# Rescheduling of the adaLN modulation tiles: wider pair spacing, and eight tiles per layer moved into the gap after the output projection, six of them held in the idle branch buffer

A Trainium2 kernel in raw Bass, reviewed for correctness before it was run.

## The reference

~~~python
import jax, jax.numpy as jnp
from jax import lax
import numpy as np
D_MODEL = 1024
BATCH = 1
SEQ = 512
DEPTH = 2
DEC_BATCH = 8
DEC_SEQ = 1
PAST_LEN = 4096
PAGE_SIZE = 128
CHUNK = 128
A_GROUPS = 4
D_A = D_MODEL // 2
A_GROUP_DIM = D_A // A_GROUPS
D_B = D_MODEL // 2
CONV_B_WIDTH = 3
D_C = D_MODEL // 2
CONV_C_WIDTH = 31
N_BRANCHES = 3
D_BR = D_MODEL // 2
D_IN = 2 * D_A + 3 * D_B + 2 * D_C + N_BRANCHES * D_MODEL
N_KEYS = 128
N_EXPERTS = N_KEYS * N_KEYS
PEER_HEADS = 8
PEER_TOPK = 16
D_KEY = 256
D_KEY_HALF = D_KEY // 2
PEER_BLOCK = 128
EPS = 1e-6
kernel_name = "gated_branch_chunkmlp_shortconv_conformer_peer_decode"
def rmsnorm(x, g):
    xf = x.astype(jnp.float32)
    y = xf * lax.rsqrt(jnp.mean(xf * xf, axis=-1, keepdims=True) + EPS)
    return (y * g.astype(jnp.float32)).astype(x.dtype)
def layernorm(x, g, b):
    xf = x.astype(jnp.float32)
    mu = jnp.mean(xf, axis=-1, keepdims=True)
    var = jnp.mean(jnp.square(xf - mu), axis=-1, keepdims=True)
    y = (xf - mu) * lax.rsqrt(var + EPS)
    return (y * g.astype(jnp.float32) + b.astype(jnp.float32)).astype(x.dtype)
def causal_dwconv(hist, z, w):
    width, ch = w.shape
    zz = jnp.concatenate([hist.astype(z.dtype), z], axis=1)
    y = lax.conv_general_dilated(zz, w[:, None, :].astype(z.dtype), window_strides=(1,), padding='VALID',
                                 dimension_numbers=('NWC', 'WIO', 'NWC'), feature_group_count=ch)
    return y, zz[:, -(width - 1):]
def chunk_spatial_gate(u, v, w_s, b_s):
    bsz, t, _ = v.shape
    pad = (-t) % CHUNK
    vp = jnp.pad(v, ((0, 0), (0, pad), (0, 0)))
    nc = vp.shape[1] // CHUNK
    vc = vp.reshape(bsz, nc, CHUNK, A_GROUPS, A_GROUP_DIM)
    mask = jnp.tril(jnp.ones((CHUNK, CHUNK), dtype=bool))
    w = jnp.where(mask[None], w_s, jnp.zeros_like(w_s)).astype(v.dtype)
    mixed = jnp.einsum('gts,bcsgd->bctgd', w, vc) + jnp.transpose(b_s).astype(v.dtype)[None, None, :, :, None]
    mixed = mixed.reshape(bsz, nc * CHUNK, D_A)[:, :t]
    return u * mixed
def peer(h, w_query, sub_keys, expert_u, expert_v):
    bsz, t, d = h.shape
    xf = h.reshape(bsz * t, d)
    n = xf.shape[0]
    pad = (-n) % PEER_BLOCK
    blocks = jnp.pad(xf, ((0, pad), (0, 0))).reshape(-1, PEER_BLOCK, d)
    def one_block(xb):
        q = (xb @ w_query).reshape(PEER_BLOCK, PEER_HEADS, 2, D_KEY_HALF)
        s = jnp.einsum('thpk,hpnk->thpn', q, sub_keys).astype(jnp.float32)
        s_top, i_top = lax.top_k(s, PEER_TOPK)
        cand = s_top[:, :, 0, :, None] + s_top[:, :, 1, None, :]
        cand_idx = i_top[:, :, 0, :, None] * N_KEYS + i_top[:, :, 1, None, :]
        cand = cand.reshape(PEER_BLOCK, PEER_HEADS, PEER_TOPK * PEER_TOPK)
        cand_idx = cand_idx.reshape(PEER_BLOCK, PEER_HEADS, PEER_TOPK * PEER_TOPK)
        best, pos = lax.top_k(cand, PEER_TOPK)
        idx = jnp.take_along_axis(cand_idx, pos, axis=-1)
        g = jax.nn.softmax(best, axis=-1)
        u = expert_u[idx]
        v = expert_v[idx]
        a = jax.nn.gelu(jnp.einsum('td,thkd->thk', xb, u))
        return jnp.einsum('thk,thkd->td', (g * a.astype(jnp.float32)).astype(v.dtype), v)
    out = lax.map(one_block, blocks).reshape(-1, d)[:n]
    return out.reshape(bsz, t, d).astype(h.dtype)
def trunk_layer(x, c, hist_b, hist_c, norm_g, ada_w, ada_b, w_in, ln_a_g, ln_a_b, w_spatial, b_spatial,
                conv_b_w, conv_c_w, conv_c_b, ln_c_g, ln_c_b, w_branch, w_out,
                peer_w_query, peer_sub_keys, peer_u, peer_v):
    bsz, t, d = x.shape
    mod = (jax.nn.silu(c) @ ada_w + ada_b)[:, None, :]
    shift1, scale1, gate1, shift2, scale2, gate2 = jnp.split(mod, 6, axis=-1)
    h = rmsnorm(x, norm_g[0]) * (1.0 + scale1) + shift1
    z = h @ w_in
    sizes = [D_A, D_A, D_B, D_B, D_B, D_C, D_C]
    cuts = [int(s) for s in np.cumsum(sizes)]
    ua, va, hb, bb, cb, ac, gc, zg = jnp.split(z, cuts, axis=-1)
    ua = jax.nn.gelu(ua)
    va = layernorm(jax.nn.gelu(va), ln_a_g, ln_a_b)
    ya = chunk_spatial_gate(ua, va, w_spatial, b_spatial)
    conv_in_b = cb * hb
    conv_out_b, new_hist_b = causal_dwconv(hist_b, conv_in_b, conv_b_w)
    yb = bb * conv_out_b
    glu = ac * jax.nn.sigmoid(gc)
    conv_out_c, new_hist_c = causal_dwconv(hist_c, glu, conv_c_w)
    yc = jax.nn.silu(layernorm(conv_out_c + conv_c_b, ln_c_g, ln_c_b))
    gates = jax.nn.sigmoid(zg).reshape(bsz, t, N_BRANCHES, d)
    merged = (gates[:, :, 0] * (ya @ w_branch[0]) + gates[:, :, 1] * (yb @ w_branch[1])
              + gates[:, :, 2] * (yc @ w_branch[2]))
    x = x + gate1 * (merged @ w_out)
    h2 = rmsnorm(x, norm_g[1]) * (1.0 + scale2) + shift2
    x = x + gate2 * peer(h2, peer_w_query, peer_sub_keys, peer_u, peer_v)
    return x, va, new_hist_b, new_hist_c
def setup_inputs(seed: int = 0) -> dict:
    key = jax.random.key(seed)
    ks = jax.random.split(key, 30)
    f32 = jnp.float32
    nrm = lambda k, shape, s: jax.random.normal(k, shape, f32) * s
    return {
        "x_prompt": nrm(ks[0], (BATCH, SEQ, D_MODEL), 1.0),
        "x_sample": nrm(ks[1], (DEC_BATCH, DEC_SEQ, D_MODEL), 1.0),
        "c_prompt": nrm(ks[2], (BATCH, D_MODEL), 1.0),
        "c_sample": nrm(ks[3], (DEC_BATCH, D_MODEL), 1.0),
        "state_conv_b": nrm(ks[4], (DEPTH, DEC_BATCH, CONV_B_WIDTH - 1, D_B), 0.5),
        "state_conv_c": nrm(ks[5], (DEPTH, DEC_BATCH, CONV_C_WIDTH - 1, D_C), 0.5),
        "norm_g": 1.0 + nrm(ks[6], (DEPTH, 2, D_MODEL), 0.1),
        "final_g": 1.0 + nrm(ks[7], (D_MODEL,), 0.1),
        "ada_w": nrm(ks[8], (DEPTH, D_MODEL, 6 * D_MODEL), 0.5 * D_MODEL ** -0.5),
        "ada_b": nrm(ks[9], (DEPTH, 6 * D_MODEL), 0.05),
        "w_in": nrm(ks[10], (DEPTH, D_MODEL, D_IN), D_MODEL ** -0.5),
        "ln_a_g": 1.0 + nrm(ks[11], (DEPTH, D_A), 0.1),
        "ln_a_b": nrm(ks[12], (DEPTH, D_A), 0.1),
        "w_spatial": nrm(ks[13], (DEPTH, A_GROUPS, CHUNK, CHUNK), CHUNK ** -0.5),
        "b_spatial": 1.0 + nrm(ks[14], (DEPTH, A_GROUPS, CHUNK), 0.1),
        "conv_b_w": nrm(ks[15], (DEPTH, CONV_B_WIDTH, D_B), CONV_B_WIDTH ** -0.5),
        "conv_c_w": nrm(ks[16], (DEPTH, CONV_C_WIDTH, D_C), CONV_C_WIDTH ** -0.5),
        "conv_c_b": nrm(ks[17], (DEPTH, D_C), 0.1),
        "ln_c_g": 1.0 + nrm(ks[18], (DEPTH, D_C), 0.1),
        "ln_c_b": nrm(ks[19], (DEPTH, D_C), 0.1),
        "w_branch": nrm(ks[20], (DEPTH, N_BRANCHES, D_BR, D_MODEL), D_BR ** -0.5),
        "w_out": nrm(ks[21], (DEPTH, D_MODEL, D_MODEL), D_MODEL ** -0.5),
        "peer_w_query": nrm(ks[22], (DEPTH, D_MODEL, PEER_HEADS * D_KEY), D_MODEL ** -0.5),
        "peer_sub_keys": nrm(ks[23], (DEPTH, PEER_HEADS, 2, N_KEYS, D_KEY_HALF), D_KEY_HALF ** -0.5),
        "peer_u": nrm(ks[24], (DEPTH, N_EXPERTS, D_MODEL), D_MODEL ** -0.5),
        "peer_v": nrm(ks[25], (DEPTH, N_EXPERTS, D_MODEL), PEER_HEADS ** -0.5),
    }
def reference(x_prompt, x_sample, c_prompt, c_sample, state_conv_b, state_conv_c,
              norm_g, final_g, ada_w, ada_b, w_in, ln_a_g, ln_a_b, w_spatial, b_spatial,
              conv_b_w, conv_c_w, conv_c_b, ln_c_g, ln_c_b, w_branch, w_out,
              peer_w_query, peer_sub_keys, peer_u, peer_v):
    bp = x_prompt.shape[0]
    xp, xs = x_prompt, x_sample
    zero_b = jnp.zeros((bp, CONV_B_WIDTH - 1, D_B), x_prompt.dtype)
    zero_c = jnp.zeros((bp, CONV_C_WIDTH - 1, D_C), x_prompt.dtype)
    v_s_list, hb_p_list, hb_s_list, hc_p_list, hc_s_list = [], [], [], [], []
    for l in range(DEPTH):
        lw = (norm_g[l], ada_w[l], ada_b[l], w_in[l], ln_a_g[l], ln_a_b[l], w_spatial[l], b_spatial[l],
              conv_b_w[l], conv_c_w[l], conv_c_b[l], ln_c_g[l], ln_c_b[l], w_branch[l], w_out[l],
              peer_w_query[l], peer_sub_keys[l], peer_u[l], peer_v[l])
        xp, _, hb_p, hc_p = trunk_layer(xp, c_prompt, zero_b, zero_c, *lw)
        xs, v_s, hb_s, hc_s = trunk_layer(xs, c_sample, state_conv_b[l], state_conv_c[l], *lw)
        v_s_list.append(v_s)
        hb_p_list.append(hb_p)
        hb_s_list.append(hb_s)
        hc_p_list.append(hc_p)
        hc_s_list.append(hc_s)
    y_prompt = rmsnorm(xp, final_g)
    y_sample = rmsnorm(xs, final_g)
    new_chunk_v_sample = jnp.stack(v_s_list)
    new_conv_b_prompt = jnp.stack(hb_p_list)
    new_conv_b_sample = jnp.stack(hb_s_list)
    new_conv_c_prompt = jnp.stack(hc_p_list)
    new_conv_c_sample = jnp.stack(hc_s_list)
    return (y_prompt, y_sample, new_chunk_v_sample, new_conv_b_prompt, new_conv_b_sample,
            new_conv_c_prompt, new_conv_c_sample)
_drawn_inputs = setup_inputs
def setup_inputs(seed=0):
    import zlib
    import numpy as np
    out = dict(_drawn_inputs(seed))
    spreads = {}
    factors = {'b_spatial': 2.833, 'ln_c_g': 2.865, 'ln_c_b': 3.403}
    for name, (base, spread) in spreads.items():
        noise = np.random.default_rng([zlib.crc32(name.encode()), seed]).standard_normal(out[name].shape)
        drawn = base * np.exp(spread * noise) if base else spread * noise
        out[name] = __import__('jax').numpy.asarray(drawn.astype(out[name].dtype))
    for name, factor in factors.items():
        out[name] = (out[name] * factor).astype(out[name].dtype)
    return out
~~~

## The kernel before

This version passed the check below.

Parts that the change does not touch are left out, as marked.

~~~python
from contextlib import ExitStack
import concourse.bass as bass
from concourse import mybir
F32 = mybir.dt.float32
F32R = mybir.dt.float32r
U32 = mybir.dt.uint32
ALU = mybir.AluOpType
ACT = mybir.ActivationFunctionType
AX_X = mybir.AxisListType.X
P = 128
D = 1024
KC = D // P
SEQ = 512
NS = 8
T = SEQ + NS
HT = T // 2
H1P = SEQ - HT
NC = 1 + NS
DEPTH = 2
BC = 4
WB, WC = 3, 31
EPS = 1e-6
NMOD = 6 * KC
HEADS, TOPK = 8, 16
HP = 2 * HEADS
NBLK = 128
ND = 392
GT = T - ND
RT_TOK, RT_N = 98, 4
ROUTED = RT_N + 1
PIECES = 11
GS = 7
GB = 28
GBN = ND // GB
NSUB = ND // GS
PICKS = HEADS * TOPK
ROWS = 5
NEG = -3.0e38
T_V, T_U, T_B, T_C, T_BB, T_BR, T_O, T_Q, T_EU, T_ED = 0, 4, 8, 16, 24, 28, 64, 72, 88, 216
NT = T_ED + NBLK
RAW_PER_SLOT = NT // 4
MIX, FIRST_UP = 5, HP // 4
MIXED = MIX * FIRST_UP
def mixed_tile(p):
    i, s = divmod(p, MIX)
    return T_Q + 4 * i + s if s < 4 else T_EU + i
BATCHES = NMOD // 4
FIRST_BATCHES = 2 * KC // 4
FIRST_ORDER = (2, 3, 0, 1)
OWN_PAIRS = (3, 5, 7, 9, 11, 13, T_BB + 1, T_BB + 3, *range(T_BR, T_BR + 16, 2))
GAP_1, GAP_2 = T_V + 1, T_O + KC
NEXT_PAIRS = (*range(T_BR + 25, T_O, 2), T_O, GAP_2)
TILE_STEP = {4 * FIRST_BATCHES + n: (0, w) for n, w in enumerate(w for w in OWN_PAIRS for _ in range(2))}
for _l in range(1, DEPTH):
    TILE_STEP |= {4 * BATCHES * _l + n: (_l - 1, w) for n, w in enumerate(w for w in NEXT_PAIRS for _ in range(2))}
    TILE_STEP |= {4 * BATCHES * _l + 2 * len(NEXT_PAIRS) + n: (_l, w) for n, w in enumerate(
        (GAP_1,) * 4 + tuple(w for w in OWN_PAIRS[0:1] + OWN_PAIRS[3:] for _ in range(2)))}
assert 2 * (len(OWN_PAIRS) + len(NEXT_PAIRS)) == NMOD and sorted(TILE_STEP) == list(range(4 * FIRST_BATCHES, NMOD * DEPTH))
RAW_TILES = [g for g in sorted(TILE_STEP) if TILE_STEP[g][1] != GAP_1]
GROUPS = 4
CW = P // GROUPS
def tiles_at(l, w):
    return [g for g in TILE_STEP if TILE_STEP[g] == (l, w)]
def before(g):
    n = RAW_TILES.index(g)
    return RAW_TILES[n - 2] if n >= 2 else None
def loads_at(l, w):
    return [g for g in RAW_TILES if TILE_STEP[g][0] == l and TILE_STEP.get(before(g)) == (l, w - 1)]
def loads_first(l):
    return [g for g in RAW_TILES if TILE_STEP[g][0] == l and (before(g) is None or TILE_STEP[before(g)][0] < l)]
def batches_at(l, w):
    return [g // 4 for g in tiles_at(l, w) if g % 4 == 3]
M_BR, M_O, M_Q, M_EU, M_ED = 28, 76, 84, 100, 228
NM = M_ED + NBLK
G_BR, G_O, G_Q, G_EU, G_ED = 24, 72, 80, 96, 224
NG = G_ED // 2
G_FROM = FIRST_UP + ROUTED * PIECES
G_ON = G_FROM + 1
G_END = G_ON + NSUB
def sq_groups(j):
    if j == 0:
        return [[*range(KC)]]
    return [[*range(KC - 1)], [KC - 1]] if j % 2 else [[0], [1], [2], [3, 4], [5, 6], [7]]
def sq_sums_by(j, g):
    return sum(len(sq_groups(i)) for i in range(j)) + g + 1
def sq_adds_by(j, g):
    return sum(len(s) > 1 for i in range(j) for s in sq_groups(i)) + sum(len(s) > 1 for s in sq_groups(j)[0:g + 1])
def row_turns(l, k):
    return l * -(-(PICKS - k % ROWS) // ROWS) + (k // ROWS + 1)
BB_TAPS = (4, 6, 6, 6)
BR_TAPS = ((7, 7, 3, 6, 2, 2, 7, 7, 7, 6, 2, 2), (7, 7, 3, 6, 2, 2, 6, 6, 5, 0, 0, 0), (0,) * 12)
SAMPLES_AT = ((0, 4), (0, 5), (0, 10), (0, 11))
assert sum(BB_TAPS) + sum(map(sum, BR_TAPS)) == BC * WC
FIRST_ADD, LAST_ADD = 8, 124
def adds_at(block):
# ... lines 96 to 98 left out
    return range(by(block), by(block + 1))
assert [k for b in range(NBLK) for k in adds_at(b)] == list(range(PICKS))
BATCH = PICKS // 8
AHEAD = BATCH + BATCH // 2
PAR = {}
# ... lines 104 to 109 left out
NPAR = _at
# ... lines 111 to 126 left out
UPDATE_ORDER = (4, 5, 6, 7, 0, 1, 2, 3)
def build(nc, stream, x_t, c_t, final_g, ada_params, params, hist_b, hist_c, sub_keys,
          y_out, v_out, hb_p, hb_s, hc_p, hc_s):
    hidden_dram = nc.dram_tensor("hidden_dram", (P, NBLK, ND), F32).ap()
    gate_dram = nc.dram_tensor("gate_dram", (GBN // 2, P, NBLK // 4, 2, 4 * GB), F32).ap()
    hid_tok = nc.dram_tensor("hid_tok", (P, NBLK, GT), F32).ap()
# ... lines 133 to 135 left out
    with ExitStack() as ctx:
        def sb(stack, name, shape, dt=F32):
            return stack.enter_context(nc.sbuf_tensor(name, shape, dt))
        def sem(name):
            return ctx.enter_context(nc.semaphore(name))
# ... lines 141 to 255 left out
        turned.close()
        third = ExitStack()
        hid_in2 = sb(third, "hid_in2", [P, 4, ND])
        gate_in2 = sb(third, "gate_in2", [P, GBN, 4 * GB])
        third.close()
        peer.close()
        pg = ctx.enter_context(nc.psum_tensor("pg", [P, 2, 2, 512], F32))
        pm = ctx.enter_context(nc.psum_tensor("pm", [P, 4, 512], F32))
        raw_in = [sem(f"raw_in{s}") for s in range(4)]
        cond_in, x_in, fin_in, ada_par_in = sem("cond_in"), sem("x_in"), sem("fin_in"), sem("ada_par_in")
        first_in = [sem(f"first_in{b}") for b in range(FIRST_BATCHES)]
        ada_in = [sem("ada_in0"), sem("ada_in1")]
        gap_in = sem("gap_in")
        par_in = sem("par_in")
        keys_in = sem("keys_in")
        consts = sem("consts")
        passed = sem("passed")
        silu_ready = sem("silu_ready")
        ada_used, ada_row_ready, ada_prod, mod_taken = (sem(n) for n in ("ada_used", "ada_row_ready", "ada_prod", "mod_taken"))
        sq_ready, sq_added, sq_used = sem("sq_ready"), sem("sq_added"), sem("sq_used")
        std_ready, nb_ready, hi_of_nb, a_part = (sem(n) for n in ("std_ready", "nb_ready", "hi_of_nb", "a_part"))
        hi_ready, lo_ready = sem("hi_ready"), sem("lo_ready")
        prod = sem("prod")
        pg_free = [sem("pg_free0"), sem("pg_free1")]
        v_prod, v_gelu, v_stats, v_std, v_ready = (sem(n) for n in ("v_prod", "v_gelu", "v_stats", "v_std", "v_ready"))
# ... lines 281 to 287 left out
        src_ready = sem("src_ready")
        yhi_ready, y_ready = sem("yhi_ready"), sem("y_ready")
        sig_ready, sig_used = sem("sig_ready"), sem("sig_used")
        c_sum, c_cent, c_sq, c_sqsum, c_std, c_norm = (sem(n) for n in ("c_sum", "c_cent", "c_sq", "c_sqsum", "c_std", "c_norm"))
# ... lines 292 to 308 left out
        y_fin, y_done = sem("y_fin"), sem("y_done")
        counts_from_one = [mod_taken, lo_ready, *pg_free, s_prod, s_copied, *hid_out, *g_out, g_free, rt_ready, rt_prod]
        counts_from_two = [g_prod]
        own_act, own_dve, own_pool = sem("own_act"), sem("own_dve"), sem("own_pool")
# ... lines 313 to 319 left out
        def gated_parts(g):
            if g % 2:
                return tuple(t[:, 0:4 * ND].rearrange("p (j t) -> p j t", j=4) for t in (a_hi, a_lo))
            return h_hi0, h_lo0
        def group_in(g):
# ... lines 325 to 328 left out
        def gates_of(n):
            m, k = divmod(n, GB // GS)
            return gate_buf[:, m % 2, :, k * GS:(k + 1) * GS]
        def samples(t):
            return t[:, :].rearrange("p (k t) -> p k t", k=KC)[:, :, SEQ:T]
        first_tiles = [raw[:, :, :, :], *(t[:, 0:4 * KC * P].rearrange("p (s k m) -> p s k m", s=4, k=KC) for t in (
            merged[:, :, :].rearrange("p k t -> p (k t)"), ys[:, :, :, :].rearrange("p b c t -> p (b c t)"))), last_first[:, :, :, :]]
        gap_tiles = [t[:, 0:KC * P].rearrange("p (k m) -> p k m", k=KC) for z in range(2) for t in (
            hid_in01[:, z].rearrange("p j t -> p (j t)"), gate_in01[:, z].rearrange("p b x -> p (b x)"))]
        def square_of(j, n):
            if j == 0:
                return sq[:, n, :] if n < 2 else ys[:, 2, n - 2, :] if n < 6 else glu[:, n - 6, 0:T]
            return sq[:, n, :] if n < 2 else merged[:, n - 2, :]
        def in_gap(g):
            return TILE_STEP.get(g, (0, 0))[1] == GAP_1
        def ada_bank(b):
            if b < FIRST_BATCHES:
                return pg[:, b // 2, b % 2]
            return pg[:, 1, 0] if in_gap(4 * b) else pm[:, 2 + b % 2]
        PARTS = ((0, 0, HT, 0, HT), (1, 0, H1P, HT, SEQ))
        block = ctx.enter_context(nc.Block())
        @block.sync
        def _(sp):
            for count in counts_from_one:
                sp.sem_inc(count, 1)
            for count in counts_from_two:
                sp.sem_inc(count, 2)
            sp.sem_inc(row_used, ROWS)
            sp.dma_start(cond[:, :, :], c_t).then_inc(cond_in, 16)
            for b, n in enumerate(FIRST_ORDER):
                sp.dma_start(first_tiles[b], stream[4 * n:4 * n + 4].rearrange("n p k m -> p n k m")).then_inc(first_in[b], 16)
                if b == 0:
                    sp.dma_start(x[:, :, :], x_t).then_inc(x_in, 16)
                    sp.dma_start(ada_par[:, :, :], ada_params).then_inc(ada_par_in, 16)
            def load(l, r, s):
                sp.dma_start(raw[:, s], stream[bass.ds(l * (NMOD + NT) + r, 1)].rearrange("o p k m -> p (o k) m")
                             ).then_inc(raw_in[s], 16)
            for l in range(DEPTH):
                if l == 0:
                    sp.dma_start(fin_g[:, :], final_g).then_inc(fin_in, 16)
                    sp.wait_ge(ada_used, 4)
                for s in range(4):
                    if l:
                        sp.wait_ge(lo_ready, l * NT + (s - 3) + 1)
                    load(l, NMOD + s, s)
                with sp.Fori(1, T_Q // 4) as i:
                    for s in range(4):
                        sp.wait_ge(lo_ready, l * NT + i * 4 + (s - 3) + 1)
                        load(l, i * 4 + (NMOD + s), s)
                for n in range(T_Q, T_EU + 8):
                    sp.wait_ge(lo_ready, l * NT + (n - 3) + 1)
                    load(l, NMOD + (mixed_tile(n - T_Q) if n < T_Q + MIXED else n), n % 4)
                with sp.Fori(0, NBLK // 4) as i:
                    for s in range(4):
                        sp.wait_ge(lo_ready, l * NT + i * 4 + (T_EU + 8 + s - 3) + 1)
                        load(l, i * 4 + (NMOD + T_EU + 8 + s), s)
                        sp.wait_ge(hid_ready, l * NBLK + i * 4 + (s + 1))
                        sp.dma_start(hidden_dram[:, bass.ds(i * 4 + s, 1), :].rearrange("p o t -> p (o t)"), hid[:, s, 0:ND]).then_inc(hid_out[s], 16)
                        sp.dma_start(hid_tok[:, bass.ds(i * 4 + s, 1), :].rearrange("p o t -> p (o t)"), hid[:, s, ND:T]).then_inc(hid_out[s], 16)
                with sp.Fori((T_ED + 8) // 4, NT // 4) as i:
                    for s in range(4):
                        sp.wait_ge(lo_ready, l * NT + i * 4 + (s - 3) + 1)
                        load(l, i * 4 + (NMOD + s), s)
            for k in range(KC):
# ... lines 393 to 396 left out
        def _(pool):
# ... lines 398 to 416 left out
            for l in range(DEPTH):
# ... lines 418 to 429 left out
                if l == 0:
                    pool.wait_ge(ada_used, 4 * FIRST_BATCHES)
                own.do(pool.memset(cin[:, :, 0:WB - 1], 0.0))
                own.do(pool.memset(glu[:, :, 0:WC - 1], 0.0))
                own.settle()
                pool.sem_inc(trunk_init, 1)
                pool.wait_ge(par_in, (l + 1) * (16 * (1 + 2 * BC)))
                pool.sem_inc(passed, 1)
                w_s = p_("w_s").rearrange("p (g t) -> p g t", g=BC)
                own.do(pool.affine_select(out=w_s, in_=w_s, compare_op=ALU.is_ge, fill=0.0, base=0,
# ... lines 440 to 442 left out
                pool.wait_ge(v_ready, l + 1)
                pool.sem_inc(passed, 1)
                pool.dma_start(v_out[bass.ds(l, 1)].rearrange("o s d -> (o s) d"), v_tok[P - NS:P, 4, :]).then_inc(early_out, 16)
                pool.wait_ge(cin_ready, l + 1)
                pool.sem_inc(passed, 1)
                pool.dma_start(hb_p[bass.ds(l, 1)].rearrange("o p c w -> p (o c) w"), cin[:, :, SEQ:SEQ + WB - 1]).then_inc(early_out, 16)
                for c in range(BC):
                    pool.dma_start(hb_s[bass.ds(l, 1)].rearrange("o p c s w -> p (o c) s w")[:, c], cin_s[:, c, :, 1:WB]).then_inc(early_out, 16)
                pool.wait_ge(glu_ready, l + 1)
                pool.sem_inc(passed, 1)
                pool.dma_start(hc_p[bass.ds(l, 1)].rearrange("o p c w -> p (o c) w"), glu[:, :, SEQ:SEQ + WC - 1]).then_inc(late_out, 16)
                for c in range(BC):
                    pool.dma_start(hc_s[bass.ds(l, 1)].rearrange("o p c s w -> p (o c) s w")[:, c], glu_s[:, c, :, 1:WC]).then_inc(late_out, 16)
                own.restart()
                pool.wait_ge(a_part, (l + 1) * (2 * KC))
                pool.wait_ge(late_out, (l + 1) * (16 * (1 + BC)))
                pool.sem_inc(passed, 1)
                pool.dma_start(keys[:, :, :], sub_keys[bass.ds(l, 1)].rearrange("o p h n -> p (o h) n")).then_inc(keys_in, 16)
                def gather_row(k):
                    pool.wait_ge(row_used, l * PICKS + (k + 1))
                    pool.sem_inc(passed, 1)
                    pool.indirect_dma_start(rows[:, k % ROWS, :], None, rows_v, bass.IndirectOffsetOnAxis(ap=at_v[:, k:k + 1], axis=0)
                                            ).then_inc(row_in[k % ROWS], 16)
                def gather_hidden(k):
                    pool.indirect_dma_start(hid_pick[:, k:k + 1], None, hid_elems, bass.IndirectOffsetOnAxis(ap=at_e[:, k:k + 1], axis=0)
                                            ).then_inc(elem_in[k // BATCH], 16)
                def one_lo(n):
                    pool.wait_ge(one_hi_ready, l * NSUB + (n + 1))
                    g = g_lo[:, n * GS:(n + 1) * GS].unsqueeze(2).to_broadcast([P, GS, P])
                    own.link(pool.tensor_tensor(one_j[:, n % 2, 1], one_j[:, n % 2, 1].bitcast(F32), g, ALU.mult))
                    pool.sem_inc(one_lo_ready, 1)
                pool.wait_ge(at_ready, l + 1)
                pool.sem_inc(passed, 1)
                for k in range(ROWS):
                    gather_row(k)
# ... lines 478 to 480 left out
                for s in range(4):
                    pool.wait_ge(hid_out[s], (l + 1) * (32 * NBLK // 4) + 1)
                pool.sem_inc(passed, 1)
                for k in range(AHEAD):
                    gather_hidden(k)
                for k in range(ROWS, PICKS):
                    gather_row(k)
                    if AHEAD + k - ROWS < PICKS:
                        gather_hidden(AHEAD + k - ROWS)
            pool.wait_ge(early_out, DEPTH * 16 * (2 + BC))
            pool.wait_ge(late_out, DEPTH * 16 * (1 + BC))
        @block.scalar
        def _(act):
# ... lines 494 to 504 left out
            def square(l, base, n):
                k = n if base else UPDATE_ORDER[n]
                if l and base == 0:
                    act.wait_ge(x_upd, (l - 1) * KC + n + 1)
                    if n == 0:
                        act.wait_ge(x_smp, l)
                act.activation(square_of(l * 2 + base, n), x[:, k, :], ACT.Square).then_inc(sq_ready, 1)
            def std(l, base, scale):
                act.wait_ge(sq_used, sq_sums_by(l * 2 + base, len(sq_groups(l * 2 + base)) - 1))
                for h in range(2):
                    act.activation(rstd[:, h * HT:(h + 1) * HT], pm[:, h, 0:HT], ACT.Sqrt, bias=eps_t[:, 0:1], scale=scale).then_inc(std_ready, 1)
            def prepare_roots():
                act.activation(root_of_one[:, 0:1], ones[:, 0:1], ACT.Sqrt)
            def ada_rows(b):
                act.wait_ge(ada_used, 4 * (b + 1))
                if 0 < b < FIRST_BATCHES:
                    act.wait_ge(ada_prod, b)
                own.link(act.copy(ada_row[:, :], ada_bank(b)))
                act.sem_inc(ada_row_ready, 1)
            def load_ada(g):
                layer, n = divmod(g, NMOD)
                act.sem_inc(passed, 1)
                z = RAW_TILES.index(g) % 2
                act.dma_start(ada_raw[:, z], stream[layer * (NMOD + NT) + n]).then_inc(ada_in[z], 16)
            def load_gap(l, n):
                act.sem_inc(passed, 1)
                act.dma_start(gap_tiles[n], stream[l * (NMOD + NT) + 4 * FIRST_BATCHES + n]).then_inc(gap_in, 16)
            def ada_before(l, w):
                for g in loads_at(l, w):
                    act.wait_ge(ada_used, before(g) + 1)
                    load_ada(g)
            def ada_after(l, w):
                for b in batches_at(l, w):
                    ada_rows(b)
            def modulate(l, w):
                shift = 3 * KC * w
                nth = (l * 2 + w) * (KC + 1)
                def prompt(k, n):
                    act.wait_ge(nb_ready, nth + n)
                    act.activation(a_hi[:, k * T:k * T + SEQ], merged[:, k, 0:SEQ], ACT.Identity, bias=mod[:, shift + k, 0:1]
                                   ).then_inc(hi_of_nb, 1)
                def of_samples(n):
                    act.wait_ge(nb_ready, nth + n)
                    act.copy(samples(a_hi), merged[:, :, SEQ:T]).then_inc(hi_of_nb, 1)
                if l == 0 and w == 0:
                    act.wait_ge(mod_taken, FIRST_BATCHES)
                    for k in range(4):
                        prompt(k, k + 1)
                    ada_rows(3)
                    act.wait_ge(mod_taken, FIRST_BATCHES + 1)
                    for k in range(4, KC):
                        if k == 6:
# ... lines 557 to 568 left out
            for l in range(DEPTH):
# ... lines 570 to 642 left out
                for c in range(BC):
                    ada_before(l, T_BB + c)
                    act.wait_ge(prod, l * NM + (T_BB + c + 1))
                    split(l, 7, c)
                    ada_after(l, T_BB + c)
# ... lines 648 to 654 left out
                for b in range(3):
                    for step in range(12):
# ... lines 657 to 672 left out
                        split(l, 0, n + 4)
                        ada_after(l, n)
                        if step == 2:
                            act.wait_ge(src_ready, l * 3 + (b + 1))
                            own.link(act.copy(y_hi[:, :, :], ys[:, b, :, :]))
                            act.sem_inc(yhi_ready, 1)
                        if b == 1 and step == 9:
                            act.wait_ge(c_cent, l + 1)
                            for c in range(BC):
                                if c >= 2:
                                    act.wait_ge(c_sqsum, l * BC + (c - 1))
                                own.link(act.activation(sq[:, c % 2, :], ys[:, 2, c, :], ACT.Square))
                                act.sem_inc(c_sq, 1)
                        if b == 1 and step == 10:
                            act.wait_ge(c_sqsum, (l + 1) * BC)
                            for h in range(2):
# ... lines 689 to 691 left out
                            act.sem_inc(c_std, 1)
                        if b == 2 and step == 0:
                            act.wait_ge(c_norm, l + 1)
                            for c in range(BC):
                                own.do(act.activation(ys[:, 2, c, :], ys[:, 2, c, :], ACT.Silu,
                                                      bias=p_("ln_c_b")[:, c:c + 1], scale=p_("ln_c_g")[:, c:c + 1]))
                            own.settle()
                            act.sem_inc(src_ready, 1)
                    own.restart()
                merged_hi(range(6, KC))
                prepare_roots()
                for k in range(KC):
                    ada_before(l, T_O + k)
                    act.wait_ge(prod, l * NM + (M_O + k + 1))
                    split(l, 0, T_O + 4 + k)
                    ada_after(l, T_O + k)
                    act.wait_ge(x_mid, l * KC + (k + 1))
                    square(l, 1, k)
                std(l, 1, 1.0 / D)
                modulate(l, 1)
                ada_after(l, GAP_2)
                own.restart()
                act.wait_ge(keys_in, (l + 1) * 16)
                def take_scores(l, i, s):
                    act.wait_ge(s_prod, l * HP + i * 4 + (s + 1) + 1)
                    act.wait_ge(s_used, l * (HP + 2) + i * 4 + (s + 1))
                    b = 2 * (s % 2)
                    own.do(act.copy(score[0:RT_TOK, s % 2, 0:4, :], pm[0:RT_TOK, b, :].rearrange("p (t n) -> p t n", t=4)))
                    own.do(act.copy(score[:, s % 2, 4, :], pm[:, b + 1, 0:P]))
                    own.settle()
                    act.sem_inc(s_copied, 1)
                for p in range(MIXED):
                    i, s = divmod(p, MIX)
                    if s < 4:
                        act.wait_ge(s_prod, l * HP + i * 4 + (s - 1 if s >= 1 else 0) + 1)
                        read_product(l, M_Q + p + 1, p, lambda h, s=s: q_t[:, s % 2, h * HT:(h + 1) * HT], ACT.Copy)
                        act.sem_inc(q_ready, 1)
                    else:
                        act.wait_ge(hid_out[i], l * (NBLK // 4) * 32 + 1)
                        read_product(l, M_Q + p + 1, p, lambda h, i=i: hid[:, i, h * HT:(h + 1) * HT], ACT.Gelu_apprx_tanh)
                        act.sem_inc(hid_ready, 1)
                    split(l, 0, T_Q + 4 + p)
# ... lines 734 to 744 left out
                def load_group(g):
                    hid_to, gate_to = group_in(g)
                    act.sem_inc(passed, 1)
                    act.dma_start(hid_to[:, :, :], hidden_dram[:, 4 * g:4 * g + 4, :]).then_inc(down_in[g % 3], 16)
                    act.dma_start(gate_to.rearrange("p (b z) x -> p b (z x)", z=2), gate_dram.rearrange("b p g z x -> p g b (z x)")[:, g]
# ... lines 750 to 830 left out
        def _(dve):
            own = Steps(dve, own_dve)
            tt = dve.tensor_tensor
            def split(l, m, s):
                dve.wait_ge(hi_ready, l * NT + m + 1)
                tt(ring(False, s), raw[:, s], ring(True, s).bitcast(F32), ALU.subtract).then_inc(lo_ready, 1)
            def take(l, m):
# ... lines 838 to 1319 left out
        def _(pe):
# ... lines 1321 to 1327 left out
            def weights(l, m):
                pe.wait_ge(lo_ready, l * NT + m + 1 + 1)
            def buffer(l, g, parity):
                pe.wait_ge(pg_free[parity], l * NG + g + 1)
            def chunk(k, h):
                return act_chunk(a_hi, k, h), act_chunk(a_lo, k, h)
            def product(parity, s, rhs, ks=range(KC)):
                outs = [pg[:, parity, h, 0:HT] for h in range(2)]
                for n, k in enumerate(ks):
                    mm = both(outs, (w_hi[:, s, k, :], w_lo[:, s, k, :]), [rhs(n, h) for h in range(2)], n == 0, n == len(ks) - 1)
                mm.then_inc(prod, 1)
            def square_sum(l, base, g):
                groups = sq_groups(l * 2 + base)
                if len(groups[g]) == 1:
                    pe.wait_ge(sq_ready, l * (2 * KC) + (base * KC + groups[g][0] + 1))
                else:
                    pe.wait_ge(sq_added, sq_adds_by(l * 2 + base, g))
                square = square_of(l * 2 + base, groups[g][0])
                for h in range(2):
                    mm = pe.matmul(pm[:, h, 0:HT], ones[:, :], square[:, h * HT:(h + 1) * HT], start=g == 0, stop=g == len(groups) - 1)
                mm.then_inc(sq_used, 1)
            def in_groups(out, tile):
                for n in range(KC // GROUPS):
                    for g in range(GROUPS):
# ... lines 1352 to 1355 left out
            def first_ada(b):
                pe.wait_ge(first_in[b], 16)
                in_groups(ada_bank(b), lambda k: first_tiles[b][:, :, k, :]).then_inc(ada_used, 4)
                if b >= 1:
                    ada_turn(b - 1)
            def ada_gap(g):
                pe.wait_ge(gap_in, g // NMOD * 64)
                pe.wait_ge(mod_taken, g // 4)
                for s in range(4):
                    mm = in_groups(ada_bank(g // 4)[:, s * P:(s + 1) * P], lambda k: gap_tiles[s][:, k, :])
                mm.then_inc(ada_used, 4)
            def ada_pair(g):
                b, h = g // 4, g % 4 // 2
                if h == 0:
                    pe.wait_ge(mod_taken, b)
                for z in range(2):
                    pe.wait_ge(ada_in[z], (RAW_TILES.index(g + z) // 2 + 1) * 16)
                out = ada_bank(b)[:, 2 * h * P:2 * (h + 1) * P]
                in_groups(out, lambda k: ada_raw[:, :, k, :]).then_inc(ada_used, 2)
            def ada_turn(b):
                pe.wait_ge(ada_row_ready, b + 1)
                pe.sem_inc(passed, 1)
                for s in range(4):
                    mm = pe.matmul(ada_bank(b)[:, s * NC:(s + 1) * NC], ada_row[:, s * P:(s + 1) * P], group_sum[:, :], start=True, stop=True)
                mm.then_inc(ada_prod, 1)
            def ada_step(l, w):
                for b in batches_at(l, w - 1):
                    ada_turn(b)
                for g in tiles_at(l, w):
                    if in_gap(g):
                        if g % 4 == 0:
                            ada_gap(g)
                    elif g % 2 == 0:
                        ada_pair(g)
            pe.wait_ge(consts, 1)
            pe.wait_ge(silu_ready, 1)
            for l in range(DEPTH):
# ... lines 1393 to 1398 left out
                else:
                    pe.wait_ge(x_upd, (l - 1) * KC + 2)
                    pe.wait_ge(x_smp, l)
                    for g in range(len(sq_groups(l * 2))):
                        square_sum(l, 0, g)
                    ada_step(l, GAP_1)
                def v_parts(t, k):
                    t0 = t * P if t < 4 else T - P
# ... lines 1407 to 1430 left out
                for w in range(T_U, T_C):
                    weights(l, w)
                    if w == T_U + 1:
                        pe.wait_ge(mod_taken, l * BATCHES + FIRST_BATCHES + (2 if l else 1))
                    buffer(l, w // 2 - 2, w % 2)
                    product(w % 2, w % 4, chunk)
                    ada_step(l, w)
                for w in range(T_C, T_BB):
# ... lines 1439 to 1441 left out
                    if w == T_C:
                        pe.wait_ge(v_ready, l + 1)
                        pe.wait_ge(mask_done, l + 1)
                        pe.wait_ge(mod_taken, l * BATCHES + (FIRST_BATCHES + 3) + 1)
                        for g in range(BC):
                            mm = pe.transpose(pm[:, 0, g * P:(g + 1) * P], v_tok[:, 4, g * P:(g + 1) * P], ident[:, :])
# ... lines 1448 to 1457 left out
                for s in range(4):
                    weights(l, T_BB + s)
                    buffer(l, (T_BB - 4 + s) // 2, s % 2)
                    product(s % 2, s, chunk)
                    if s == 0:
                        pe.wait_ge(glu_ready, l + 1)
                    ada_step(l, T_BB + s)
                for b in range(3):
                    for step in range(12):
                        s = step % 4
                        weights(l, T_BR + 12 * b + step)
                        if step < 4 or 6 <= step < 10:
                            d = step if step < 4 else step - 2
# ... lines 1471 to 1473 left out
                        else:
                            q = (step - 4) if step < 6 else step - 8
                            if q == 0:
                                pe.wait_ge(y_ready, l * 3 + (b + 1))
                            for e in range(2):
                                d = 2 * q + e
                                g = G_BR + 16 * b + (4 + d if d < 4 else 8 + d)
                                buffer(l, g // 2, g % 2)
                                product(g % 2, s, lambda n, h: (y_hi[:, n, h * HT:(h + 1) * HT], y_lo[:, n, h * HT:(h + 1) * HT]),
                                        range(4 * e, 4 * e + 4))
                        if b == 2 and step == 0:
                            pe.wait_ge(c_std, l + 1)
                        ada_step(l, T_BR + 12 * b + step)
                        if b == 1 and step == 9:
                            pe.wait_ge(conv_ready, l + 1)
                            for c in range(BC):
                                for h in range(2):
                                    mm = pe.matmul(pm[:, h, 0:HT], ones[:, :], ys[:, 2, c, h * HT:(h + 1) * HT], start=c == 0, stop=c == BC - 1)
                            mm.then_inc(c_sum, 1)
                        if b == 1 and step == 10:
                            pe.wait_ge(mod_taken, (l + 1) * BATCHES + 1)
                            for c in range(BC):
                                pe.wait_ge(c_sq, l * BC + (c + 1))
                                for h in range(2):
                                    mm = pe.matmul(pm[:, 2 + h, 0:HT], ones[:, :], sq[:, c % 2, h * HT:(h + 1) * HT], start=c == 0, stop=c == BC - 1)
                                mm.then_inc(c_sqsum, 1)
                for ks in (range(4), range(4, 6), range(6, KC)):
                    for s in range(2):
                        if ks[0] == 0:
                            weights(l, T_O + s)
                            buffer(l, G_O // 2, s)
                        for k in ks:
                            pe.wait_ge(mlo_ready, l * KC + k + 1)
                            mm = both([pg[:, s, h, 0:HT] for h in range(2)], (w_hi[:, s, k, :], w_lo[:, s, k, :]),
                                      [chunk(k, h) for h in range(2)], k == 0, k == KC - 1)
                        if ks[-1] == KC - 1:
                            mm.then_inc(prod, 1)
                for k in range(KC):
                    if k >= 2:
                        weights(l, T_O + k)
                        buffer(l, G_O // 2 + k // 2, k % 2)
                        product(k % 2, k % 4, chunk)
                    ada_step(l, T_O + k)
                square_sum(l, 1, 0)
                ada_step(l, GAP_2)
                square_sum(l, 1, 1)
                def scores(l, i, s):
                    pe.wait_ge(keys_in, (l + 1) * 16)
                    pe.wait_ge(q_ready, l * HP + i * 4 + (s + 1))
                    pe.wait_ge(s_copied, l * HP + i * 4 + (s - 1 if s >= 1 else 0) + 1)
                    k = keys[:, bass.ds(i * 4 + s, 1), :].rearrange("p o n -> p (o n)")
                    b = 2 * (s % 2)
                    for t in range(RT_N):
                        pe.matmul(pm[0:RT_TOK, b, t * P:(t + 1) * P], q_t[:, s % 2, t * RT_TOK:(t + 1) * RT_TOK], k, start=True, stop=True)
                    pe.matmul(pm[:, b + 1, 0:P], q_t[:, s % 2, ND:T], k, start=True, stop=True).then_inc(s_prod, 1)
                for s in range(2):
                    weights(l, T_Q + s)
                    buffer(l, G_Q // 2, s)
                for k in range(KC):
                    pe.wait_ge(a_part, l * (2 * KC) + KC + k + 1)
                    for s in range(2):
                        mm = both([pg[:, s, h, 0:HT] for h in range(2)], (w_hi[:, s, k, :], w_lo[:, s, k, :]),
                                  [chunk(k, h) for h in range(2)], k == 0, k == KC - 1)
                        if k == KC - 1:
                            mm.then_inc(prod, 1)
                ada_step(l, GAP_2 + 1)
                scores(l, 0, 0)
                if l + 1 < DEPTH:
                    pe.wait_ge(mod_taken, (l + 1) * BATCHES + FIRST_BATCHES + 1)
                for p in range(2, MIXED):
                    i, s = divmod(p, MIX)
                    weights(l, T_Q + p)
                    buffer(l, (G_Q + p) // 2, p % 2)
                    product(p % 2, p % 4, chunk)
                    if s:
                        scores(l, i, s - 1)
                def up(l, i, k):
                    weights(l, i * 4 + (T_EU + k))
                    buffer(l, i * 2 + (G_EU // 2 + k // 2), k % 2)
                    product(k % 2, k % 4, chunk)
                def gates(l, i, n):
# ... lines 1555 to 1619 left out
                for b in range(2):
                    for j in range(4):
                        down_block(l, 15, j, b, last=b == 1 and j == 3)
            pe.wait_ge(x_upd, (DEPTH - 1) * KC + 2)
            pe.wait_ge(x_smp, DEPTH)
            for g in range(len(sq_groups(DEPTH * 2))):
                square_sum(DEPTH, 0, g)
def _lay_out(i, np):
    L = DEPTH
# ... lines 1629 to 1679 left out
_OUTS = {
# ... lines 1681 to 1683 left out
def kernel(**inputs):
# ... lines 1685 to 1689 left out
    args = {k: nc.dram_tensor(k, a.shape, mybir.dt.from_np(a.dtype), kind="ExternalInput").ap() for k, a in arrays.items()}
    args |= {k: nc.dram_tensor(k, s, F32, kind="ExternalOutput").ap() for k, s in _OUTS.items()}
# ... lines 1692 to 1701 left out
~~~

## The change

The modulation matrix tiles are streamed and multiplied between the main products. The change spaces these pairs further apart during the branch steps and moves two whole batches per layer into the gap where the tensor engine waits for the second norm. Six of those eight tiles are prefetched into `ys`, which is idle after the last branch, so the gap does not wait on the two-slot `ada_raw` ring. Layer 1 uses the same gap for its own second-gate batches, and two of the waits on `mod_taken` are derived from the schedule through `batches_by`.

~~~diff
--- before.py
+++ after.py
@@ -46,18 +46,22 @@
     return T_Q + 4 * i + s if s < 4 else T_EU + i
 BATCHES = NMOD // 4
 FIRST_BATCHES = 2 * KC // 4
 FIRST_ORDER = (2, 3, 0, 1)
-OWN_PAIRS = (3, 5, 7, 9, 11, 13, T_BB + 1, T_BB + 3, *range(T_BR, T_BR + 16, 2))
 GAP_1, GAP_2 = T_V + 1, T_O + KC
-NEXT_PAIRS = (*range(T_BR + 25, T_O, 2), T_O, GAP_2)
-TILE_STEP = {4 * FIRST_BATCHES + n: (0, w) for n, w in enumerate(w for w in OWN_PAIRS for _ in range(2))}
-for _l in range(1, DEPTH):
-    TILE_STEP |= {4 * BATCHES * _l + n: (_l - 1, w) for n, w in enumerate(w for w in NEXT_PAIRS for _ in range(2))}
-    TILE_STEP |= {4 * BATCHES * _l + 2 * len(NEXT_PAIRS) + n: (_l, w) for n, w in enumerate(
-        (GAP_1,) * 4 + tuple(w for w in OWN_PAIRS[0:1] + OWN_PAIRS[3:] for _ in range(2)))}
-assert 2 * (len(OWN_PAIRS) + len(NEXT_PAIRS)) == NMOD and sorted(TILE_STEP) == list(range(4 * FIRST_BATCHES, NMOD * DEPTH))
-RAW_TILES = [g for g in sorted(TILE_STEP) if TILE_STEP[g][1] != GAP_1]
+OWN_PAIRS = (3, 5, 7, 9, 11, 13, T_BB + 1, T_BB + 3, *(T_BR + n for n in (1, 3, 6, 8, 11, 13, 16, 18)))
+NEXT_PAIRS = tuple(T_BR + n for n in (25, 28, 31, 34))
+LAST_PAIRS = (3, 9, 11, 13, T_BB + 1, T_BB + 3, *(T_BR + n for n in (1, 4, 7, 10)))
+def steps_of(pairs):
+    return [w for w in pairs for _ in range(2)]
+assert DEPTH == 2
+TILE_STEP = {4 * FIRST_BATCHES + n: at for n, at in enumerate(
+    [(0, w) for w in steps_of(OWN_PAIRS + NEXT_PAIRS) + [GAP_2] * KC] + [(1, w) for w in [GAP_1] * 4 + steps_of(LAST_PAIRS) + [GAP_2] * KC])}
+assert sorted(TILE_STEP) == list(range(4 * FIRST_BATCHES, NMOD * DEPTH))
+AT_GAP_2 = [[g for g in sorted(TILE_STEP) if TILE_STEP[g] == (l, GAP_2)] for l in range(DEPTH)]
+assert all(a[0] % 4 == 0 for a in AT_GAP_2)
+HELD = KC - 2
+RAW_TILES = [g for g in sorted(TILE_STEP) if TILE_STEP[g][1] != GAP_1 and not any(g in a[2:] for a in AT_GAP_2)]
 GROUPS = 4
 CW = P // GROUPS
 def tiles_at(l, w):
     return [g for g in TILE_STEP if TILE_STEP[g] == (l, w)]
@@ -69,8 +73,10 @@
 def loads_first(l):
     return [g for g in RAW_TILES if TILE_STEP[g][0] == l and (before(g) is None or TILE_STEP[before(g)][0] < l)]
 def batches_at(l, w):
     return [g // 4 for g in tiles_at(l, w) if g % 4 == 3]
+def batches_by(l, w):
+    return FIRST_BATCHES + sum(g % 4 == 3 and TILE_STEP[g] < (l, w) for g in TILE_STEP)
 M_BR, M_O, M_Q, M_EU, M_ED = 28, 76, 84, 100, 228
 NM = M_ED + NBLK
 G_BR, G_O, G_Q, G_EU, G_ED = 24, 72, 80, 96, 224
 NG = G_ED // 2
@@ -264,9 +270,9 @@
         raw_in = [sem(f"raw_in{s}") for s in range(4)]
         cond_in, x_in, fin_in, ada_par_in = sem("cond_in"), sem("x_in"), sem("fin_in"), sem("ada_par_in")
         first_in = [sem(f"first_in{b}") for b in range(FIRST_BATCHES)]
         ada_in = [sem("ada_in0"), sem("ada_in1")]
-        gap_in = sem("gap_in")
+        gap_in, held_in = sem("gap_in"), sem("held_in")
         par_in = sem("par_in")
         keys_in = sem("keys_in")
         consts = sem("consts")
         passed = sem("passed")
@@ -338,8 +344,9 @@
         def square_of(j, n):
             if j == 0:
                 return sq[:, n, :] if n < 2 else ys[:, 2, n - 2, :] if n < 6 else glu[:, n - 6, 0:T]
             return sq[:, n, :] if n < 2 else merged[:, n - 2, :]
+        held_tiles = ys[:, :, :, :].rearrange("p a b t -> p (a b t)")[:, 0:HELD * KC * P].rearrange("p (n k m) -> p n k m", n=HELD, k=KC)
         def in_gap(g):
             return TILE_STEP.get(g, (0, 0))[1] == GAP_1
         def ada_bank(b):
             if b < FIRST_BATCHES:
@@ -456,8 +463,9 @@
                 own.restart()
                 pool.wait_ge(a_part, (l + 1) * (2 * KC))
                 pool.wait_ge(late_out, (l + 1) * (16 * (1 + BC)))
                 pool.sem_inc(passed, 1)
+                pool.wait_ge(ada_used, AT_GAP_2[l][-1] + 1)
                 pool.dma_start(keys[:, :, :], sub_keys[bass.ds(l, 1)].rearrange("o p h n -> p (o h) n")).then_inc(keys_in, 16)
                 def gather_row(k):
                     pool.wait_ge(row_used, l * PICKS + (k + 1))
                     pool.sem_inc(passed, 1)
@@ -528,8 +536,13 @@
                 act.dma_start(ada_raw[:, z], stream[layer * (NMOD + NT) + n]).then_inc(ada_in[z], 16)
             def load_gap(l, n):
                 act.sem_inc(passed, 1)
                 act.dma_start(gap_tiles[n], stream[l * (NMOD + NT) + 4 * FIRST_BATCHES + n]).then_inc(gap_in, 16)
+            def load_held(l, n):
+                act.wait_ge(y_ready, (l + 1) * 3)
+                act.sem_inc(passed, 1)
+                layer, at = divmod(AT_GAP_2[l][2 + n], NMOD)
+                act.dma_start(held_tiles[:, n], stream[layer * (NMOD + NT) + at]).then_inc(held_in, 16)
             def ada_before(l, w):
                 for g in loads_at(l, w):
                     act.wait_ge(ada_used, before(g) + 1)
                     load_ada(g)
@@ -704,13 +717,17 @@
                     ada_before(l, T_O + k)
                     act.wait_ge(prod, l * NM + (M_O + k + 1))
                     split(l, 0, T_O + 4 + k)
                     ada_after(l, T_O + k)
+                    if k < HELD // 2:
+                        load_held(l, 2 * k)
+                        load_held(l, 2 * k + 1)
                     act.wait_ge(x_mid, l * KC + (k + 1))
                     square(l, 1, k)
                 std(l, 1, 1.0 / D)
+                ada_rows(AT_GAP_2[l][0] // 4)
                 modulate(l, 1)
-                ada_after(l, GAP_2)
+                ada_rows(AT_GAP_2[l][4] // 4)
                 own.restart()
                 act.wait_ge(keys_in, (l + 1) * 16)
                 def take_scores(l, i, s):
                     act.wait_ge(s_prod, l * HP + i * 4 + (s + 1) + 1)
@@ -1367,12 +1384,18 @@
             def ada_pair(g):
                 b, h = g // 4, g % 4 // 2
                 if h == 0:
                     pe.wait_ge(mod_taken, b)
-                for z in range(2):
-                    pe.wait_ge(ada_in[z], (RAW_TILES.index(g + z) // 2 + 1) * 16)
                 out = ada_bank(b)[:, 2 * h * P:2 * (h + 1) * P]
-                in_groups(out, lambda k: ada_raw[:, :, k, :]).then_inc(ada_used, 2)
+                if g in RAW_TILES:
+                    for z in range(2):
+                        pe.wait_ge(ada_in[z], (RAW_TILES.index(g + z) // 2 + 1) * 16)
+                    in_groups(out, lambda k: ada_raw[:, :, k, :]).then_inc(ada_used, 2)
+                else:
+                    l = TILE_STEP[g][0]
+                    n = AT_GAP_2[l].index(g) - 2
+                    pe.wait_ge(held_in, (l + 1) * HELD * 16)
+                    in_groups(out, lambda k: held_tiles[:, n:n + 2, k, :]).then_inc(ada_used, 2)
             def ada_turn(b):
                 pe.wait_ge(ada_row_ready, b + 1)
                 pe.sem_inc(passed, 1)
                 for s in range(4):
@@ -1490,9 +1513,9 @@
                                 for h in range(2):
                                     mm = pe.matmul(pm[:, h, 0:HT], ones[:, :], ys[:, 2, c, h * HT:(h + 1) * HT], start=c == 0, stop=c == BC - 1)
                             mm.then_inc(c_sum, 1)
                         if b == 1 and step == 10:
-                            pe.wait_ge(mod_taken, (l + 1) * BATCHES + 1)
+                            pe.wait_ge(mod_taken, batches_by(l, T_BR + 22) + 1)
                             for c in range(BC):
                                 pe.wait_ge(c_sq, l * BC + (c + 1))
                                 for h in range(2):
                                     mm = pe.matmul(pm[:, 2 + h, 0:HT], ones[:, :], sq[:, c % 2, h * HT:(h + 1) * HT], start=c == 0, stop=c == BC - 1)
@@ -1514,10 +1537,14 @@
                         buffer(l, G_O // 2 + k // 2, k % 2)
                         product(k % 2, k % 4, chunk)
                     ada_step(l, T_O + k)
                 square_sum(l, 1, 0)
-                ada_step(l, GAP_2)
+                for g in AT_GAP_2[l][0:4:2]:
+                    ada_pair(g)
                 square_sum(l, 1, 1)
+                for g in AT_GAP_2[l][4:8:2]:
+                    ada_pair(g)
+                ada_turn(AT_GAP_2[l][0] // 4)
                 def scores(l, i, s):
                     pe.wait_ge(keys_in, (l + 1) * 16)
                     pe.wait_ge(q_ready, l * HP + i * 4 + (s + 1))
                     pe.wait_ge(s_copied, l * HP + i * 4 + (s - 1 if s >= 1 else 0) + 1)
@@ -1535,12 +1562,11 @@
                         mm = both([pg[:, s, h, 0:HT] for h in range(2)], (w_hi[:, s, k, :], w_lo[:, s, k, :]),
                                   [chunk(k, h) for h in range(2)], k == 0, k == KC - 1)
                         if k == KC - 1:
                             mm.then_inc(prod, 1)
-                ada_step(l, GAP_2 + 1)
+                ada_turn(AT_GAP_2[l][4] // 4)
                 scores(l, 0, 0)
-                if l + 1 < DEPTH:
-                    pe.wait_ge(mod_taken, (l + 1) * BATCHES + FIRST_BATCHES + 1)
+                pe.wait_ge(mod_taken, batches_by(l, T_EU) + 1)
                 for p in range(2, MIXED):
                     i, s = divmod(p, MIX)
                     weights(l, T_Q + p)
                     buffer(l, (G_Q + p) // 2, p % 2)
~~~

## The check

The check is the build for the chip, then a run in the instruction-level simulator with its race detector on. The run must end, and the outputs must be finite and agree with the reference within bounds. The ways it can end:

A. it passes
B. a data race: two accesses to the same memory (SBUF, PSUM or DRAM) that nothing orders, a PSUM bank conflict among them
C. a semaphore race: a wait that different increments can meet, or an increment or clear that is not ordered with a wait and can change what the wait sees
D. deadlock or hang: instructions wait on each other for ever, whether the build finds the cycle, the simulator stops, or the run times out
E. NaN or inf turns up in an output or on the way
F. wrong values: finite, but they differ from the reference by more than the check allows
G. a read of memory that was never written or still holds another tile's data, or an access out of bounds
H. the build refuses the kernel: no space, an operand or instruction that the hardware rules do not allow, or a check of the builder such as low-precision accumulation
I. the chip stops the program with an error

## The review, before the run

**Schedule.** `OWN_PAIRS` has 16 pairs, `NEXT_PAIRS` 4 and `LAST_PAIRS` 10. Layer 0 covers g = 16..47, 48..55 and 56..63 (GAP_2). Layer 1 covers 64..67 (GAP_1), 68..87 and 88..95 (GAP_2). That is all of 16..95, so the assert holds. `RAW_TILES` keeps 56, 57, 88 and 89, so pairs stay even-aligned and the `ada_in` counts hold. Tiles 56 and 57 load at step 63. `loads_first(1)` gives 68 and 69, behind 56 and 57.

**Mod contents.** Layer 0's gap holds batches 14 and 15, the next layer's first scale. Layer 1's gap holds 22 and 23, its second gate, needed only at the final update. Safe.

**`held_tiles`.** 6·8·128 = 6144 floats fit in 3·4·520 = 6240. Loads follow `act.wait_ge(y_ready, (l + 1) * 3)`, after the last visible reads of `ys`. `held_in` gains 96 per layer and the PE waits for the full `(l + 1) * HELD * 16`. The keys load now waits for `ada_used` 64 or 96. Other peer buffers are written after PE work that follows the pairs, as far as the shown code tells.

**Banks and waits.** Batches 14 and 22 use `pm[:, 2]`; 15 and 23 use `pm[:, 3]`. `pe.wait_ge(mod_taken, b)` frees each bank from batch b-2. `batches_by(l, T_BR + 22) + 1` is 13 and 23. `batches_by(l, T_EU) + 1` is 17 and 25, before `scores` reaches banks 2 and 3. The open square-sum group sits in banks 0 and 1, so pairs between its two halves do not disturb it.

**DVE.** Its code is unchanged and not shown. It must take both gap batches, presumably through `batches_at(l, GAP_2)`, in layer 1 as well. If that were guarded for layer 0 only, the wait for 25 would hang. The ACT and PE calls in the old version were unguarded, so this is a lesser risk.

**`ada_row`, the least trusted place.** There is one `ada_row` buffer. `ada_rows(b)` on ACT overwrites it entirely, and `ada_turn(b)` on PE reads it. The only explicit guard against overwriting too early is `if 0 < b < FIRST_BATCHES: act.wait_ge(ada_prod, b)`.

For later batches the protection was implicit. `ada_step` ran `ada_turn(b-1)` before the last pair of batch b. So `act.wait_ge(ada_used, 4 * (b + 1))` proved that the earlier turn had finished reading.

The new gap order on PE is: pairs 56 and 58, `square_sum(l, 1, 1)`, pairs 60 and 62, then `ada_turn(14)`. Now `ada_used` reaches 64 before `ada_turn(14)` reads `ada_row`. On ACT the order is `ada_rows(14)`, `modulate(l, 1)`, `ada_rows(15)`. The last waits only for `ada_used >= 64`, and the `ada_prod` wait is skipped because 15 is not below 4.

Could `modulate` supply the edge? Its visible waits are on `nb_ready`, which DVE raises from `std_ready`. That rests on `sq_used`, raised by PE before pairs 60 and 62. An edge through `ada_prod` and DVE would need DVE to take batch 14 before the norm. In the old version batch 15's turn came after the query products, which need every `a_part`, so DVE's GAP_2 take must follow the norm. Both batches now fall under that one point. No visible chain runs from the matmuls of `ada_turn(14)` to the copy of `ada_rows(15)`.

The same pattern recurs with 22 and 23. In practice the modulation work probably delays the copy past the reads, so values may come out right. A detector that follows semaphores would still report a write after an unordered read.

**Numerics.** Same products, same order within a tile, same fp32 data. No new uninitialised read.

Chances: A 17%, B 68%, C 3%, D 6%, E 1%, F 2%, G 1%, H 2%, I 0%.
Forecast: B.

## The result

The version failed with a data race.

~~~text
RaceCondition: Single-core race (core 0)
WRITE(ada_row) without proper synchronization with prior op READ(ada_row) which is PE instruction #3707, but this WRITE is only synchronized with PE instructions through #3706.
Prior Instruction I-22784 :  PE Matmult out=[dt.float32@pm_set+1024:[[2048, 128], [1, 9]]] in=[dt.float32@group_sum_set:[[9, 128], [1, 9]], dt.float32@ada_row_set:[[512, 128], [1, 128]]] start_tensor_calc=True stop_tensor_calc=True tile_size=(128, 128) tile_position=(0, 0) 
Current Instruction I-4041 : ACT TensorCopy wait:S[ada_used]>=64 out=[dt.float32@ada_row_set:[[512, 128], [1, 512]]] in=[dt.float32@pm_set+1536:[[2048, 128], [1, 512]]]  update:S[own_act]++1
~~~

## The repair

A later version passed the same check. Against the failing version:

~~~diff
--- before.py
+++ after.py
@@ -519,19 +519,19 @@
                 act.activation(square_of(l * 2 + base, n), x[:, k, :], ACT.Square).then_inc(sq_ready, 1)
             def std(l, base, scale):
                 act.wait_ge(sq_used, sq_sums_by(l * 2 + base, len(sq_groups(l * 2 + base)) - 1))
                 for h in range(2):
                     act.activation(rstd[:, h * HT:(h + 1) * HT], pm[:, h, 0:HT], ACT.Sqrt, bias=eps_t[:, 0:1], scale=scale).then_inc(std_ready, 1)
             def prepare_roots():
                 act.activation(root_of_one[:, 0:1], ones[:, 0:1], ACT.Sqrt)
             def ada_rows(b):
                 act.wait_ge(ada_used, 4 * (b + 1))
-                if 0 < b < FIRST_BATCHES:
+                if b:
                     act.wait_ge(ada_prod, b)
                 own.link(act.copy(ada_row[:, :], ada_bank(b)))
                 act.sem_inc(ada_row_ready, 1)
             def load_ada(g):
                 layer, n = divmod(g, NMOD)
                 act.sem_inc(passed, 1)
                 z = RAW_TILES.index(g) % 2
                 act.dma_start(ada_raw[:, z], stream[layer * (NMOD + NT) + n]).then_inc(ada_in[z], 16)
             def load_gap(l, n):
~~~

## Why

**The shared buffer.** `ada_row` is a single buffer. `ada_rows(b)` on ScalarE rewrites all 512 columns with `own.link(act.copy(ada_row[:, :], ada_bank(b)))`. `ada_turn(b)` on TensorE then reads it in four matmuls, the last of which raises `ada_prod`. The forward direction is guarded by `pe.wait_ge(ada_row_ready, b + 1)`. The reverse direction, that the copy of batch b must wait for the turn of batch b-1, had an explicit wait only under `if 0 < b < FIRST_BATCHES:`, that is for b = 1, 2, 3.

**Why it held before.** For later batches the edge came from TensorE program order. `ada_step` ran `ada_turn` for the batch finished one step earlier, and only then the new pairs. In the old schedule batch 14 took its pairs at T_BR+33 and T_BR+35, and batch 15 at T_O and GAP_2. So `ada_turn(14)` ran at the start of `ada_step(l, T_O)`, ahead of both pairs of batch 15. When `ada_used` reached 64, the reads of batch 14's row were already behind it.

**What the change does.** In the gap of layer 0, `AT_GAP_2[0]` is tiles 56 to 63. TensorE now runs pairs 56 and 58, `square_sum(l, 1, 1)`, pairs 60 and 62, and then `ada_turn(AT_GAP_2[l][0] // 4)`, which is turn 14. `ada_used` therefore reaches 64 before turn 14. On ScalarE, `ada_rows(AT_GAP_2[l][4] // 4)` is `ada_rows(15)`, which waits for 4 · 16 = 64 and skips the `ada_prod` wait because 15 is not below 4.

**How the message follows.**
- The ACT write waits for `S[ada_used]>=64` and reads pm at 1536 = 3 · 512. That is bank 2 + 15 % 2, so b = 15.
- The PE read writes nine columns at pm 1024 = 2 · 512, from the first 128 columns of `ada_row`. That is s = 0 of an even batch's turn. The only such turn after the increment to 64 that can precede this write is turn 14: every later one follows turn 15 on TensorE, which waits for the row that this write makes.
- "only synchronized with PE instructions through #3706" puts that first read just outside what the wait covers.

`modulate(l, 1)` lies between the two copies on ScalarE. It hangs on `sq_used`, raised before pairs 60 and 62, so by the visible code it says nothing about turn 14. The tool confirms that no hidden path supplies the edge.

**The repair.** One condition changes: `if b:` in place of the bounded test, so `act.wait_ge(ada_prod, b)` runs for every batch but 0. Each turn adds one to `ada_prod` and turns run in batch order, so a count of 15 means turn 14 has completed. The increment sits on the turn's last matmul. This orders the real accesses and does not merely silence the check.

It adds no cycle. In ScalarE order `ada_rows(14)` comes before `modulate(l, 1)` and `ada_rows(15)`. Turn 14's own wait is for `ada_row_ready` at 15, which `ada_rows(14)` raises, and the pairs ahead of it wait for `mod_taken` at up to 15 (batch 13 taken), `ada_in` and `held_in`, none of which needs `ada_rows(15)`. For batches handled through `ada_step` the new wait is already implied by their `ada_used` wait.

Layer 1 has the same shape with batches 22 and 23: the copy waits for 96, and turn 22 follows pair 94. The printed output holds one report, so that instance is not shown. The same line covers it.

**Not involved.** `held_tiles`, `load_held`, the `ada_used` wait before the keys load, the `batches_by` waits and the wider pair spacing are untouched by the repair, and the version with them passes. Running `ada_turn` of the first gap batch after `square_sum(l, 1, 1)` and before the pairs of the second should also restore the edge (not run), but it could make TensorE wait there. Placed ahead of `square_sum(l, 1, 1)` it would deadlock, because `ada_rows` of that batch follows `std(l, 1, 1.0 / D)`, which waits for that sum.

**Not settled.** The failing run does not show whether values came out wrong, nor how close in time the two accesses were.

## On a chip

Yes, possibly: by the Trainium skill's architecture overview the engines run independently and unsynchronised access to the same memory is a real hazard. If ScalarE has finished `modulate` when `ada_used` reaches 64, its copy can run beside the four matmuls of `ada_turn(14)`, which could then take batch 15's rows for batch 14, part of the next layer's first scale. No chip run or timing is shown, so how often that would happen is unknown.

## The review in hindsight

The review named the fault and chose the right letter. The deciding step was to ask what had protected `ada_row` in the old order, instead of stopping at the presence of an `ada_prod` wait. It saw that `ada_step` ran `ada_turn(b-1)` ahead of batch b's last pair, and then wrote out the new TensorE order: "pairs 56 and 58, `square_sum(l, 1, 1)`, pairs 60 and 62, then `ada_turn(14)`". With "the `ada_prod` wait is skipped because 15 is not below 4", this predicts the tool's `wait:S[ada_used]>=64` against a PE read into bank 2.

It also tested the one alternative path, through `modulate`, and traced it to `sq_used`, which is raised too early. The argument that DVE takes batch 14 only after the norm was an inference over code left out above. The tool's report, that the write is ordered only through #3706, bears out the conclusion that no such path gives the edge.

## What to carry to other kernels

When a change moves a consumer later in one engine's program, look for every buffer whose reuse was protected by that engine's order together with a semaphore it raised after the read: a semaphore raised earlier in the program proves nothing about reads that now come after it. For a single buffer passed between two engines, check both directions, written-before-read and read-before-rewritten, at every trip. A guard limited to the first few trips, such as `0 < b < FIRST_BATCHES`, means the remaining trips rely on something implicit, which must be found again after each reordering.
